# A change to a kernel

A Trainium2 kernel in Tile. Each change is traced through the code before it is run; then its result is given, and at the end why.

## The inputs

From the reference program:

~~~python
D_MODEL = 1024
BATCH = 1
SEQ = 512
DEPTH = 4
DEC_BATCH = 1
DEC_SEQ = 64
PAST_LEN = 128
CHUNK = 64
N_MIXERS = 3
N_RG = (DEPTH + 2) // 3
N_SWA = (DEPTH + 1) // 3
N_FOX = DEPTH // 3
D_FF = 4 * D_MODEL
HEAD_DIM = 64
N_HEADS = D_MODEL // HEAD_DIM
SWA_KV_HEADS = 4
SWA_GROUP = N_HEADS // SWA_KV_HEADS
WINDOW = 128
WIN_CHUNKS = WINDOW // CHUNK
FOX_Q_BLOCK = 128
LRU_WIDTH = D_MODEL
LRU_BLOCKS = 4
LRU_BLOCK_W = LRU_WIDTH // LRU_BLOCKS
CONV_WIDTH = 4
LRU_C = 8.0
N_BUCKETS = 32
MAX_DISTANCE = 128
ALPHA = (2.0 * DEPTH) ** 0.25
BETA = (8.0 * DEPTH) ** -0.25
LN_EPS = 1e-5
ATTN_SCALE = HEAD_DIM ** -0.5
kernel_name = "hybrid_streaming_encoder_step"
~~~

The reference program's inputs, by name, type and shape:

~~~text
x_prompt: float32 [1, 512, 1024]
x_sample: float32 [1, 64, 1024]
state_rg_conv: float32 [2, 1, 3, 1024]
state_rg_h: float32 [2, 1, 1024]
cache_swa_k: float32 [1, 1, 128, 4, 64]
cache_swa_v: float32 [1, 1, 128, 4, 64]
cache_fox_k: float32 [1, 1, 128, 16, 64]
cache_fox_v: float32 [1, 1, 128, 16, 64]
cache_fox_logf: float32 [1, 1, 128, 16]
ln_gain: float32 [4, 2, 1024]
ln_bias: float32 [4, 2, 1024]
ffn_w_up: float32 [4, 1024, 4096]
ffn_w_down: float32 [4, 4096, 1024]
rg_w_in: float32 [2, 1024, 2048]
rg_conv_w: float32 [2, 4, 1024]
rg_conv_b: float32 [2, 1024]
rg_gate_w: float32 [2, 4, 256, 512]
rg_gate_b: float32 [2, 4, 512]
rg_lambda: float32 [2, 1024]
rg_w_out: float32 [2, 1024, 1024]
swa_w_qkv: float32 [1, 1024, 1536]
swa_sinks: float32 [1, 16]
swa_w_out: float32 [1, 1024, 1024]
rel_bias_table: float32 [32, 16]
fox_w_in: float32 [1, 1024, 3088]
fox_b_f: float32 [1, 16]
fox_w_out: float32 [1, 1024, 1024]
~~~

## The kernel

This version passes the check below. Parts that the changes do not touch are left out, as marked.

~~~python
from contextlib import ExitStack
# ... lines 2 to 8 stand in the diff
ALU = mybir.AluOpType
PSUM = bass.MemoryType.PSUM
DRAM = bass.MemoryType.DRAM
P = 128
C = 8
TP = 512
TS = 64
T = TP + TS
NH = T // 2
RT = 580
SO = 515
SLOT = 584
# ... lines 21 to 26 left out
FREE = (AF.Copy, AF.Identity, AF.Square, AF.Relu)
# ... lines 28 to 30 left out
_n = 0
for _name, _w in (("lng", 64), ("lnb", 64), ("cw", 64), ("cb", 16), ("gbr", 16), ("gbi", 16),
                  ("lam", 16), ("h0", 16), ("cst", 48), ("sink", 24), ("bf", 16)):
    _cols[_name] = _n
    _n += _w
NPAR = _n
# ... lines 37 to 58 left out
SIDX = {n: i for i, n in enumerate(SLICES)}
class Load:
    RATE = {"vector": (1.4, 105), "scalar": (1.02, 110), "gpsimd": (2.5, 120)}
    LAT = 150.0
    def __init__(self):
        self.now = 0.0
        self.t = {n: 0.0 for n in self.RATE}
        self.dma = [0.0, 0.0, 0.0]
        self.written, self.used = {}, {}
        self.func = None
    def cost(self, name, n):
        a, b = self.RATE[name]
        return a * n + b
    def pick(self, n, *names):
        return min(names, key=lambda e: max(self.t[e], self.now) + self.cost(e, n))
    def region(self, x):
        s, ap = x.offset, x.ap
        if x.space != DRAM:
            s, ap = s % ap[0][0], ap[1:]
        runs = [(s, s + 1)]
        for d, n in reversed(ap):
            lo, hi = runs[0][0], runs[-1][1]
            if d == 0 or n == 1:
                continue
            if len(runs) == 1 and d <= hi - lo or n * len(runs) > 16:
                runs = [(lo, hi + d * (n - 1))]
            else:
                runs = [(p + d * i, q + d * i) for i in range(n) for p, q in runs]
        return x.tensor.name, runs
    def ready(self, *xs, by=None):
        t = 0.0
        for x in xs:
            k, runs = self.region(x)
            for lo, hi in runs:
                t = max([t] + [w + (e != by) * self.LAT for a, b, w, e in self.written.get(k, ()) if a < hi and lo < b])
        return t
    def account(self, outs, ins, t, e=None):
        for x in ins:
            k = x.tensor.name
            self.used[k] = max(self.used.get(k, 0.0), t)
        for x in outs:
            k, runs = self.region(x)
            w = self.written.get(k, [])
            for lo, hi in runs:
                w = [v for v in w if v[0] < lo or v[1] > hi]
            self.written[k] = w + [(lo, hi, t, e) for lo, hi in runs]
    def reuse(self, old, new):
# ... lines 106 to 121 stand in the diff
            else:
                c = load.cost(name, n) + (5.4 * n if op == "reciprocal" else 0.0) + 95.0 * (len(outs) - 1)
                if name == "scalar" and a[1] not in FREE and a[1] != load.func:
# ... lines 125 to 135 stand in the diff
        for x in out.shape:
            n *= x
        d[0] = max(d[0], load.ready(src, out)) + 60.0
# ... lines 139 to 151 stand in the diff
        self.at = self.out = None
class Net:
    def __init__(self, ctx, tc, a):
        self.tc, self.nc, self.a = tc, Core(tc.nc), a
# ... lines 156 to 163 stand in the diff
        self.tacc = 0.0
        self.pint, self.rot, self.nrot = PINT, ROT, 0
        self.ndma = self.nsplit = self.npe = 0
        self.pend, self.lows = [], []
        self.wst, self.wt, self.turns = {}, {}, {}
    def nm(self, n):
        self.uid += 1
        return f"{n}_{self.uid}"
    def slot(self, n, dt=F32, shape=None):
        return self.sb.tile(shape or [P, SLOT], dt, name=self.nm(n), tag="slot", bufs=self.nslot)
    def half(self, n, dt=F32):
        return self.sb.tile([P, NH + 4], dt, name=self.nm(n), tag="half", bufs=12)
    def tiny(self, n):
        return self.sb.tile([P, 8], F32, name=self.nm(n), tag="tiny", bufs=14)
    def psum(self, tag):
        old = self.turns.get(tag, [])[-2:]
        if len(old) == 2:
            for o in list(self.pend):
                if o.out is None and any(isinstance(x, bass.AP) and x.tensor.name == old[0].tensor.name for x in o.on):
                    self.force(o)
        return self.turn(self.ps.tile([P, 512], F32, name=self.nm(tag), tag=tag, bufs=2), tag, 2)
    def turn(self, t, tag, n):
        h = self.turns.setdefault(tag, [])
        self.load.reuse(h[-n] if len(h) >= n else None, t)
        h.append(t)
        return t
    def pmain(self):
        self.nrot += 1
        return self.psum(self.rot[self.nrot % len(self.rot)])
    paux = pmain
    def par(self, name, i=0, w=1):
# ... lines 195 to 201 stand in the diff
        t = self.turn(self.sb.tile([P, 1024], F32, name=self.nm("ws"), tag="ws", bufs=STG), "ws", STG)
        n = 1024 // parts
        for k in range(parts):
            self.nc.sync.dma_start(t[:, n * k:n * k + n], self.a["w"][self.todo[i]][:, n * k:n * k + n])
            if k < parts - 1:
                yield
        self.wst[i] = t
        self.ndma += 1
    def op(self, f, engines, n, on=(), due=0.0):
        o = Op(f, engines, n, on, due)
        self.pend.append(o)
        self.pend.sort(key=lambda o: o.due)
# ... lines 214 to 220 stand in the diff
                self.force(d)
        if o.out is None:
            self.emit(o)
    def since(self, o):
        if o.at is None:
            if any(isinstance(d, Op) and d.out is None for d in o.on):
                return None
            o.at = self.load.ready(*[x for d in o.on for x in (d.out if isinstance(d, Op) else (d,))])
        return o.at
    def react(self):
        ld = self.load
        while True:
            self.start_jobs()
            for o in self.pend:
                at = self.since(o)
                if at is None:
                    continue
                e = ld.pick(o.n, *o.engines)
                if ld.t[e] <= ld.now + self.horizon and at <= max(ld.t[e], ld.now) + self.slack:
                    self.emit(o)
# ... lines 241 to 245 left out
    def split_ops(self, i, k, f, on, due, engines=DP, read=None):
        e = {}
        def hi(eng):
# ... lines 249 to 251 left out
        def lo(eng):
            l = self.slot("wl", F32R)
            eng.tensor_tensor(l[:, :512], f(), e["h"][:, :512].bitcast(F32), op=ALU.subtract)
            self.wt.setdefault(i, {})[k] = (e["h"], l)
# ... lines 256 to 258 left out
        a = self.op(hi, ("scalar",), 512, on, due - 10)
        self.wops[i, k] = self.op(lo, engines, 512, [a], due)
# ... lines 261 to 266 left out
    def wsplit(self, i, k, engines=DP, due=0.0):
        self.readers.setdefault(i, 2)
        f = self.wst[i][:, 512 * k:512 * k + 512]
        self.split_ops(i, k, lambda: f, [f], due, engines, (i, 1))
    def wpair(self, i, k, due=0.0):
        self.readers.setdefault(i, 7)
        part = lambda n, q: self.wst[i + n][:, 512 * q:512 * q + 512]
        raw = self.sums.setdefault(i, {})
        def tt(n, x, y, op, due):
            on = [raw[v][0] if isinstance(v, int) else v for v in (x, y)]
            get = lambda v: raw[v][1]["t"][:, :512] if isinstance(v, int) else v
            e = {}
            def f(eng):
                e["t"] = self.slot("ss")
                eng.tensor_tensor(e["t"][:, :512], get(x), get(y), op=op)
                self.was_read(i, 2)
                return [e["t"][:, :512]]
            raw[n] = (self.op(f, self.DP, 512, on, due), e)
        if k == 5:
            tt(5, part(1, 0), part(1, 1), ALU.add, due - 30)
# ... lines 287 to 297 left out
    def plan(self):
        self.jobs, self.sums, i = [], {}, 0
        while i < len(self.todo):
            kind, l, m = SLICES[self.todo[i]]
# ... lines 302 to 307 left out
        self.jpos = {(i, k): n for n, (i, k, _) in enumerate(self.jobs)}
        self.njob = self.nused = 0
        self.wops, self.readers, self.dues = {}, {}, {}
    def load_more(self):
        while self.ndma < len(self.todo) and self.ndma < self.nsplit + STG:
            for _ in self.stage():
                pass
    def next_job(self):
        i, k, last = self.jobs[self.njob]
        assert last < self.ndma
        (self.wsplit if k < 2 and last == i else self.wpair)(i, k, due=self.due_of(self.njob))
        self.njob += 1
        return self.wops[i, k]
    def due_of(self, n):
        d = self.dues.get(self.jobs[n][:2])
        if d is None:
            d = self.npe + 24.0 * (n - self.nused)
        return d
    def start_jobs(self):
        self.load_more()
        while self.njob < len(self.jobs) and self.njob < self.nused + 2 * self.ring:
            i, k, last = self.jobs[self.njob]
            if last >= self.ndma or i >= self.cap:
                return
            self.next_job()
    def feed(self, upto=-1):
# ... lines 334 to 337 left out
        while True:
# ... lines 339 to 341 left out
            i, k, last = self.jobs[self.njob]
            if last >= self.ndma:
                assert self.njob > upto
                return
            if self.njob <= upto or i < self.cap and self.njob < self.nused + 2 * self.ring and (
                    self.njob < self.nused + 2 * self.near or self.njob < 24 or
                    n < 2 * self.burst and self.load.ready(self.wst[last]) <= self.load.now):
# ... lines 349 to 358 left out
    def piece(self, i, k):
        n = self.jpos[i, k]
        if self.reacting:
            while self.njob <= n:
                self.load_more()
                self.next_job()
            if self.wops[i, k].out is None:
                self.force(self.wops[i, k])
        elif k not in self.wt.get(i, ()):
            self.feed(n)
        return self.wt[i][k]
    def done(self, *names):
# ... lines 371 to 376 left out
    def task(self, g):
        self.bg.append(g)
    def later(self, f, *on):
        self.mid.append((self.load.ready(*on) + self.margin, f))
    margin = 100.0
    def pump(self, force=False):
        mid, self.mid = self.mid, []
        for t, f in mid:
            if force or t <= self.load.now:
                f()
            else:
                self.mid.append((t, f))
        for g in list(self.bg):
            try:
                next(g)
            except StopIteration:
                self.bg.remove(g)
    def drain(self, tasks=None):
        while any(g in self.bg for g in (tasks if tasks is not None else self.bg)):
            self.pump(True)
    def step(self, mms, n, evac, ps=None, start=True, stop=True, resume=False):
        nc = self.nc
        ps = self.pmain() if ps is None else ps
        last = len(mms) - 1
# ... lines 401 to 414 left out
    def wmm(self, w, js, rhs):
        out = []
        for j, (rh, rl) in zip(js, rhs):
            hi, lo = (x[j // 4][:, (j % 4) * P:(j % 4) * P + P] for x in w)
# ... lines 419 to 484 left out
    def ln_task(self, half, idx, final=False):
# ... lines 486 to 554 left out
    def res_evac(self, m, first, last, lnidx, final=False):
# ... lines 556 to 577 left out
    def out_evac(self, half, m, first, last, lnidx, ps, final=False):
# ... lines 579 to 584 left out
    def out_step(self, half, name, m, pairs, rhs, first, last, lnidx, final=False):
# ... lines 586 to 610 left out
    def ffn(self, i, final=False):
# ... lines 612 to 617 left out
        for b in range(4):
# ... lines 619 to 652 left out
                def f(half, ps):
                    x = {}
                    def u():
                        if "u" not in x:
                            x["u"] = self.half("u")[:, :NH]
                        return x["u"]
                    square(m, half, u, [ps[:, :NH]], lambda: ps[:, :NH])
                    if half == 1:
                        self.ndown += 1
                        if b == 0 and self.ndown % 2 == 0:
                            self.ring = self.ring_ffn - self.ndown // 2 * (self.ring_ffn - self.ring_str) / 4
# ... lines 664 to 667 left out
            def sums(m, half, x, y, op):
                e = {}
                def add(eng):
                    e["u"] = self.half("u")[:, :NH]
                    eng.tensor_tensor(e["u"], x[:, :NH], y.out[0], op=op)
                    return [e["u"]]
                square(m, half, lambda: e["u"], [self.op(add, ("vector",), NH, [x[:, :NH], y], -1.0)])
            def unit(g):
# ... lines 676 to 683 left out
                def run(p):
                    hi, lo = self.piece(i0, p)
                    mms = []
                    for j, (rh, rl) in enumerate(rhs_of[p]()):
                        wh, wl = (t[:, j * P:j * P + P] for t in (hi, lo))
                        mms += [(wh, rh), (wh, rl), (wl, rh)]
                    n = bank[p]
                    if p in (1, 2, 4, 5):
                        x[n] = self.pmain()
                    elif p == 6:
                        self.force(x[1])
                    elif p == 7:
                        self.force(x[6])
                    elif p == 3:
                        self.force(x[5])
                    def copy(eng):
                        v = self.half("v")[:, :NH]
                        eng.activation(v, x[n][:, :NH], AF.Copy)
                        return [v]
                    def evac(_):
                        if p in (1, 5, 4, 6):
                            x[p] = self.op(copy, ("scalar",), NH, [x[n][:, :NH]], -2.0)
                        elif p == 2:
                            sums(2 * g, 0, x["w"], x[1], ALU.add)
                        elif p == 7:
                            sums(2 * g + 1, 1, x["z"], x[5], ALU.add)
                            sums(2 * g + 1, 0, x["z"], x[4], ALU.subtract)
                        elif p == 3:
                            sums(2 * g, 1, x["y"], x[6], ALU.add)
                    self.step(mms, NH, evac, x[n], p in (1, 2, 4, 5), True, p in (3, 6, 7))
                    self.used(i0, p)
# ... lines 715 to 734 left out
            last = None
            for g in range(4):
                run = unit(g)
# ... lines 738 to 746 left out
                last = run
# ... lines 748 to 763 left out
            if b < 3:
                order = [(1, 0), (1, 1)] + [(h, m) for m in range(2, 8) for h in (0, 1)]
            else:
                order = [(0, m) for m in range(2, 8)] + [(1, m) for m in range(8)]
# ... lines 768 to 775 left out
    def ffn_order(self, i):
# ... lines 777 to 780 left out
        for b in range(4):
# ... lines 782 to 791 left out
            seq = [(0, 1), (0, 2), (0, 5), (0, 4), (0, 6)]
# ... lines 793 to 815 left out
    def split_out(self, name, rhs, lnidx, second):
        def run(half, kh, j):
            for mm in range(2):
                self.out_step(half, name(kh, j), 2 * j + mm, [(4 * mm + c, 4 * kh + c) for c in range(4)], rhs,
                              kh == 0, kh == 1, lnidx)
            if half == 1:
                self.done(name(kh, j))
# ... lines 823 to 836 left out
    def rglru(self, l, lnidx):
# ... lines 838 to 840 left out
        def conv(m):
# ... lines 842 to 850 left out
            h, lo = self.slot("ch", F32R), self.slot("cl", F32R)
# ... lines 852 to 862 left out
            def f(half, ps):
                if half == 0:
                    up[m] = self.slot("up")
                    nc.gpsimd.memset(up[m][:, 0:3], 0.0)
                    nc.gpsimd.tensor_copy(up[m][:, SO:SO + 3], self.par("cst", (l * 8 + m) * 3, 3))
                    nc.gpsimd.memset(up[m][:, SO + 3 + TS:SLOT], 0.0)
                    nc.scalar.activation(up[m][:, 3:3 + NH], ps[:, :NH], AF.Copy)
                else:
                    k = TP - NH
                    copy(up[m][:, 3 + NH:3 + TP], ps[:, :k], k)
                    copy(up[m][:, SO + 3:SO + 3 + TS], ps[:, k:NH], TS)
                    self.task(conv(m))
# ... lines 875 to 921 left out
            def f(half, ps):
                if half == 0:
                    G[m] = self.slot("G")
                copy(G[m][:, half * NH:(half + 1) * NH], ps[:, :NH], NH)
                if half == 1:
                    G2.add(m)
# ... lines 928 to 939 left out
        def late():
# ... lines 941 to 974 left out
        ps = []
# ... lines 976 to 1004 left out
    def setup(self, nslot, todo=None):
        nc = self.nc
        self.nslot = nslot
        self.todo = list(range(len(SLICES))) if todo is None else todo
# ... lines 1009 to 1021 left out
        self.acc = [None, None]
# ... lines 1023 to 1035 left out
        for _ in range(9):
# ... lines 1037 to 1040 left out
        for _ in first:
# ... lines 1042 to 1044 left out
        for _ in range(2):
# ... lines 1046 to 1093 left out
class Net2(Net):
# ... lines 1095 to 1104 left out
    def _att(self):
        self.vready = False
        while self.att_on or self.units or self.flight:
            new = self.units.pop(0) if self.units and self.vready else None
            old = self.flight
            at = lambda n: [u for age, u in old if age == n]
            if new:
                new["qk"]()
            for u in at(2):
                self.transp(u)
            for u in at(3):
                u["av"]()
            for u in at(1):
                u["sc"]()
            if new:
                new["mx"]()
            for u in at(2):
                self.tevac(u)
            for u in at(3):
# ... lines 1124 to 1129 left out
    def att_finish(self):
        self.att_on = False
        while self.units or self.flight:
# ... lines 1133 to 1135 left out
    def qk3x(self, items, start=True, stop=True):
        nc = self.nc
        for i, (a, b) in enumerate(((0, 0), (0, 1), (1, 0))):
            for out, q, k in items:
# ... lines 1140 to 1142 left out
        def f(half, ps):
            if half == 0:
                store[m] = (self.slot("qh", F32R), self.slot("ql", F32R))
            s = slice(half * NH, (half + 1) * NH)
            qh, ql = store[m]
            nc.scalar.activation(qh[:, s], ps[:, :NH], AF.Copy, scale=0.125)
            nc.vector.scalar_tensor_tensor(ql[:, s], ps[:, :NH], 0.125, qh[:, s].bitcast(F32), op0=ALU.mult,
                                           op1=ALU.subtract)
        return f
    def q_sample(self, q):
        nc = self.nc
        qs = self.sb.tile([P, 2, P], F32R, name=self.nm("qs"), tag="qs", bufs=2)
# ... lines 1155 to 1160 left out
    def split2(self, hi, lo, src, eng):
        nc = self.nc
        nc.scalar.activation(hi, src, AF.Copy)
        eng.tensor_tensor(lo, src, hi.bitcast(F32), op=ALU.subtract)
# ... lines 1165 to 1172 left out
    def wait_o(self, ps):
        for p in ps:
            while p not in self.O:
                self.pump(True)
    def transp(self, u):
        u["t"] = [self.psum("t") for _ in range(2)]
# ... lines 1179 to 1198 left out
    def bias_setup(self):
# ... lines 1200 to 1204 left out
        for _ in range(16):
            yield
        ps = self.paux()
# ... lines 1208 to 1216 left out
    def swa(self, lnidx):
# ... lines 1218 to 1222 left out
        kc = self.slot("kc", shape=[P, 2, P])
        nc.sync.dma_start(kc, self.a["skc"])
        kcs = self.slot("kcs", F32R, shape=[P, 2, 2, P])
        self.split2(kcs[:, 0], kcs[:, 1], kc, nc.vector)
        ko = self.slot("ko", shape=[P, 2, 256])
# ... lines 1228 to 1232 left out
            def f(half, ps):
                if half == 0:
                    Kt[g] = (self.slot("kh", F32R), self.slot("kl", F32R))
                s = slice(half * NH, (half + 1) * NH)
                kh, kl = Kt[g]
                nc.scalar.activation(kh[:, s], ps[:, :NH], AF.Copy)
                nc.vector.tensor_tensor(kl[:, s], ps[:, :NH], kh[:, s].bitcast(F32), op=ALU.subtract)
                if half == 1:
                    nc.scalar.activation(ko[:, g, 0:P], ps[:, 384 - NH:TP - NH], AF.Copy)
                    nc.scalar.activation(ko[:, g, P + 64:256], ps[:, TP - NH:NH], AF.Copy)
                    if g == 1:
                        nc.sync.dma_start(self.a["swk"], ko)
            return f
        def bias_load(p):
            bt = self.slot("bt", shape=[P, 2, 256])
# ... lines 1248 to 1256 left out
        def bias_band(p):
            bt = B[p][0]
            nc.gpsimd.tensor_tensor(bt, bt, band[:, :256].unsqueeze(1).to_broadcast([P, 2, 256]), op=ALU.add)
        def pair(p):
# ... lines 1261 to 1264 left out
            def unit(d):
                regions = [(0, 2, 128, 0, 256), (256, 3, 256, 0, 256)] if d else [(128, 0, 0, 128, 128), (256, 1, 0, 0, 256)]
                u = {"n": (512, 512)}
                ops = [(2 * h + i, h, r[0], r[4], r[3]) for h in range(2) for i, r in enumerate(regions)]
                if d == 0:
                    ops += [(4, 0, 0, P, None), (5, 1, 0, P, None)]
                n = len(ops)
                def qk():
# ... lines 1273 to 1276 left out
                    u["s"] = [self.psum("s") for _ in range(2)]
                    for col, b, k0, _, w in regions:
                        self.qk3x([(u["s"][h][:, col:col + w], [q[i][64 * h:64 * h + 64, P * b:P * b + P] for i in range(2)],
                                    [k[i][64 * h:64 * h + 64, k0:k0 + w] for i in range(2)]) for h in range(2)])
                    if d == 0:
                        qq = [x["qs"][:, i] for i in range(2)]
                        self.qk3x([(u["s"][0][:, 0:P], qq, [kcs[:, i, g] for i in range(2)])])
                        self.qk3x([(u["s"][1][:, 0:P], qq, [k[i][:, TP - 64:T] for i in range(2)])])
                def mx():
                    bt, bs = B[p]
                    mx, nm, es, den = (self.tiny(x) for x in ("mx", "nm", "es", "den"))
                    u["nm"] = nm
                    pt = [self.slot("pt", shape=[P, 512]) for _ in range(2)]
                    u.update(pt=pt, es=es, den=den)
# ... lines 1291 to 1297 stand in the diff
                    nc.vector.tensor_tensor(m4(es), m4(nm), sk, op=ALU.subtract)
                    if d == 0:
                        sks = nsk[:, 3 * p + 2:3 * p + 3]
                        nc.vector.tensor_tensor(nm[:, 4:5], mx[:, 4:5], mx[:, 5:6], op=ALU.max)
                        nc.vector.scalar_tensor_tensor(nm[:, 4:5], nm[:, 4:5], -1.0, sks, op0=ALU.mult, op1=ALU.min)
                        nc.vector.tensor_tensor(es[:, 4:5], nm[:, 4:5], sks, op=ALU.subtract)
                def ex():
                    pt, nm, es, den = u["pt"], u["nm"], u["es"], u["den"]
                    for i, h, c, w, _ in ops:
                        o = pt[h][:, c:c + w]
                        nc.scalar.activation(o, o, AF.Exp, bias=nm[:, min(i, 4):min(i, 4) + 1], accum_out=den[:, i:i + 1])
                    ne = min(n, 5)
                    nc.scalar.activation(es[:, :ne], es[:, :ne], AF.Exp)
                def sc():
                    den, es = u["den"], u["es"]
                    ne = min(n, 5)
                    if d == 0:
                        nc.vector.tensor_tensor(den[:, 4:5], den[:, 4:5], den[:, 5:6], op=ALU.add)
                    nc.vector.tensor_tensor(den[:, :ne], den[:, :ne], es[:, :ne], op=ALU.add)
                    nc.vector.reciprocal(den[:, :ne], den[:, :ne])
                    for i, h, c, w, _ in ops:
                        self.scale(u, "p" if h else "v", h, c, w, min(i, 4))
                def av():
# ... lines 1321 to 1323 left out
                    for _, b, _, _, _ in regions:
                        js = [(1, 0)] if b == 0 else [(2 * (b % 2), b - 1), (2 * (b % 2) + 1, b)]
                        for i, (j, t) in enumerate(js):
# ... lines 1327 to 1335 left out
                u.update(qk=qk, mx=mx, ex=ex, sc=sc, av=av)
# ... lines 1337 to 1341 left out
        for m in range(8):
# ... lines 1343 to 1346 left out
            qi.append((("sq", 0, m), ev))
        vt = [self.slot("v", shape=[P, 2, 256]) for _ in range(3)]
# ... lines 1349 to 1365 left out
        for half in range(2):
# ... lines 1367 to 1375 left out
            else:
# ... lines 1377 to 1381 left out
                self.done(("sv", 0, 0), ("sv", 0, 1))
# ... lines 1383 to 1387 left out
    def fox(self, lnidx):
# ... lines 1389 to 1412 left out
        def fev(t, ps):
            nc.vector.tensor_tensor(zt[:, 16 * t:16 * t + 16], ps[:, 256:272], self.par("bf", 0, 16), op=ALU.add)
            if t == 4:
                self.task(ftask())
        def ftask():
# ... lines 1418 to 1425 left out
            for _ in self.log1p(a_, a_, t1_, t2_):
                pass
# ... lines 1428 to 1434 left out
            while not f:
# ... lines 1436 to 1439 left out
            sc = lambda o, d, i: nc.vector.tensor_tensor_scan(o, one[:16, :d.shape[1]], d, i, op0=ALU.mult, op1=ALU.add)
# ... lines 1441 to 1446 left out
            for src, c0, n in ((cc, 0, T), (cs, T, 256)):
                hi, lo = self.slot("fh", F32R), self.slot("fl", F32R)
                self.split2(hi[:16, :n], lo[:16, :n], src[:16, :n], nc.vector)
                nc.sync.dma_start(crow[:, 0, c0:c0 + n], hi[:16, :n].bitcast(F32))
                nc.sync.dma_start(crow[:, 1, c0:c0 + n], lo[:16, :n].bitcast(F32))
            prep(0)
            for _ in range(5):
# ... lines 1454 to 1458 left out
            def f(half, ps):
                if half == 0:
                    Kt[m] = (self.slot("kh", F32R), self.slot("kl", F32R))
                    kf[0] = self.slot("kf")
                s = slice(half * NH, (half + 1) * NH)
                kh, kl = Kt[m]
                nc.scalar.activation(kh[:, s], ps[:, :NH], AF.Copy)
                nc.vector.tensor_copy(kf[0][:, s], ps[:, :NH])
                nc.gpsimd.tensor_tensor(kl[:, s], kf[0][:, s], kh[:, s].bitcast(F32), op=ALU.subtract)
                if half == 1:
                    nc.sync.dma_start(self.a["fxk"][:, m, :], kf[0][:, :T])
            return f
        def cache(p):
            kc[p] = self.half("kc")
            nc.sync.dma_start(kc[p][:, :P], self.a["fkc"][:, p])
            VC[p] = self.sb.tile([P, P], F32, name=self.nm("vc"), tag="vc", bufs=3)
# ... lines 1475 to 1494 left out
        def pair(p):
            q, k = Q[p], Kt[p]
            x = {}
            def unit(blocks, sample):
# ... lines 1499 to 1503 left out
                ops = [(2 * i + h, h, r[1], r[2]) for i, r in enumerate(regs) for h in range(2)]
# ... lines 1505 to 1531 left out
                def mx():
# ... lines 1533 to 1538 left out
                def ex():
                    pt, nm, den = u["pt"], u["nm"], u["den"]
                    for i, h, c0, w in ops:
                        nc.scalar.activation(pt[h][:, c0:c0 + w], u["s"][h][:, c0:c0 + w], AF.Exp, bias=nm[:, i:i + 1],
                                             accum_out=den[:, i:i + 1])
# ... lines 1544 to 1572 left out
            def f(half, ps):
                self.q_evac(Q, m)(half, ps)
                if half == 1:
                    pair(m)
            return f
        def vproj(g, ts=range(5)):
            n = 2 if g else 4
            ws = [self.weight(("fv", g, j)) for j in range(n)]
            if ts[0] == 0:
                vt = [self.slot("v", shape=[P, 2, 256]) for _ in range(3)]
# ... lines 1583 to 1600 left out
            if t == 4:
                self.done(*(("fv", g, j) for j in range(n)))
# ... lines 1603 to 1625 left out
def _tiles(w, k0, nk, m0, nm):
    import numpy as np
# ... lines 1628 to 1631 left out
def pack(inp):
    import numpy as np
    g = {k: np.asarray(v) for k, v in inp.items()}
    cols = lambda heads, w: np.concatenate([np.arange(h * w, h * w + w) for h in heads])
    perm = cols(_pair_heads(), 64)
# ... lines 1637 to 1641 left out
    vf = np.zeros((1024, 512), fox.dtype)
# ... lines 1643 to 1645 left out
    W = np.empty((len(SLICES), P, 1024), fox.dtype)
    for i, (kind, l, m) in enumerate(SLICES):
# ... lines 1648 to 1675 left out
    fm = lambda x: np.ascontiguousarray(x.reshape(x.shape[0], C, P).transpose(2, 1, 0))
    chan = lambda v: np.ascontiguousarray(v.reshape(-1, C, P).transpose(2, 0, 1)).reshape(P, -1)
    x = np.concatenate([g["x_prompt"][0], g["x_sample"][0]], 0)
    prm = np.zeros((P, NPAR), x.dtype)
    def put(name, v):
        prm[:v.shape[0], _cols[name]:_cols[name] + v.shape[1]] = v
# ... lines 1682 to 1710 left out
    return {
        "w": W, "x": fm(x), "prm": prm, "ident": np.eye(P, dtype=np.float32), "band": band, "caus": caus,
# ... lines 1713 to 1719 left out
OUTS = {"y": (P, C, T), "rgc": (P, 2, C, 6), "rgh": (P, 2, C, 2), "swk": (P, 2, 256), "swv": (256, 256),
        "fxk": (P, C, T), "fxv": (T, 1024), "fxf": (16, T)}
def unpack(r):
    import numpy as np
    tok = lambda a: np.ascontiguousarray(a.transpose(2, 1, 0)).reshape(a.shape[2], C * P)
# ... lines 1725 to 1737 left out
def program(tc, a):
    with ExitStack() as ctx:
        ctx.enter_context(tc.manual_schedule())
        n = Net2(ctx, tc, a)
        n.setup(66)
        n.rglru(0, 0)
        n.task(n.bias_setup())
        n.ffn(0)
        n.swa(2)
        n.ffn(1)
        n.fox(4)
        n.ffn(2)
        n.rglru(1, 6)
# ... lines 1751 to 1756 stand in the diff
    from concourse.bass_utils import run_bass_kernel_spmd as _run
    nc = _bacc.Bacc("TRN2", target_bir_lowering=False, num_devices=1)
    arrays = pack(inputs)
    a = {n: nc.dram_tensor(n, v.shape, mybir.dt.from_np(v.dtype), kind="ExternalInput").ap() for n, v in arrays.items()}
    outs = {n: nc.dram_tensor("o_" + n, s, F32, kind="ExternalOutput").ap() for n, s in OUTS.items()}
    with _tile.TileContext(nc) as tc:
        program(tc, {**a, **outs})
    r = _run(nc, [arrays], core_ids=[0])
    return unpack({n: r.results[0]["o_" + n] for n in OUTS})
~~~

## The check

Each version is built for the chip and then run in the instruction-level simulator with its race detector on. The run must end, and the outputs must be finite and agree with the reference within bounds. A version can fail by a data race, a semaphore race, a deadlock, NaN or inf, wrong values, a read of memory that it has not written, or a refusal by the build. The simulator fills memory that was never written with NaN and refuses most reads of bytes that still belong to an earlier tile. Tile gives a tile its slot at its first write; tiles of one tag take their slots in the order in which the code first writes them, while other ready work may be reordered; a deadlock over slots is found when the kernel is built.

## Change 1, to the kernel above

~~~diff
--- before.py
+++ after.py
@@ -2,7 +2,7 @@
 import concourse.bass as bass
 import concourse.tile as tile
 from concourse import mybir
-from concourse._compat import with_exitstack
+from concourse.tensor_handle import PSumTensorHandle, SBTensorHandle
 F32 = mybir.dt.float32
 F32R = mybir.dt.float32r
 AF = mybir.ActivationFunctionType
@@ -106,16 +106,17 @@
         if old is not None:
             self.written[new.tensor.name] = [(0, 1 << 30, max(self.used.get(old.tensor.name, 0.0), self.ready(old)), None)]
 class Engine:
-    def __init__(self, nc, load, name):
-        self._e, self._l, self._n = getattr(nc, name), load, name
+    def __init__(self, core, *names):
+        self._c, self._l, self._names = core, core.load, names
     def __getattr__(self, op):
-        f, load, name = getattr(self._e, op), self._l, self._n
+        core, load, names = self._c, self._l, self._names
         def call(out, *a, **k):
             outs = [out] + [v for n, v in k.items() if n == "accum_out"]
             ins = [x for x in list(a) + [v for n, v in k.items() if n != "accum_out"] if isinstance(x, bass.AP)]
             n = 1
             for x in (ins[0] if op == "tensor_reduce" else out).shape[1:]:
                 n *= x
+            name = names[0] if len(names) == 1 else load.pick(n, *names)
             dep = load.ready(*ins, out, by=name)
             if name == "tensor":
                 end = load.now = max(load.now, dep) + n / 2.4 * (1 if a[0].dtype == F32R or op == "transpose" else 4) + 11.5
@@ -125,11 +126,11 @@
                     load.func, c = a[1], c + 1283.0
                 end = load.t[name] = max(load.t[name], dep) + c
             load.account(outs, ins, end, name)
-            return f(out, *a, **k)
+            core.plan.add([(e, op) for e in names], out, a, k, outs, ins, n)
         return call
 class Queue:
-    def __init__(self, nc, load):
-        self._e, self._l = nc.sync, load
+    def __init__(self, core):
+        self._c, self._l = core, core.load
     def dma_start(self, out, src):
         load, d = self._l, self._l.dma
         n = 4
@@ -139,13 +140,266 @@
         d[1] = max(d[0], d[1]) + 475.0
         d[2] = max(d[2], d[1] + 650.0) + n / 360.0
         load.account([out], [src], d[2] + 1000.0)
-        return self._e.dma_start(out, src)
+        self._c.plan.add([("sync", "dma_start")], out, (src,), {}, [out], [src], n)
 class Core:
     def __init__(self, nc):
-        self.load = Load()
+        self.load, self.plan = Load(), Plan(nc)
         for n in ("tensor", "vector", "scalar", "gpsimd"):
-            setattr(self, n, Engine(nc, self.load, n))
-        self.sync = Queue(nc, self.load)
+            setattr(self, n, Engine(self, n))
+        self.sync = Queue(self)
+    def any(self, *names):
+        return Engine(self, *names)
+class Tile:
+    def __init__(self, pool, shape, dt, name, tag, bufs):
+        self.pool, self.shape, self.dt, self.name, self.tag, self.bufs = pool, shape, dt, name, tag, bufs
+        self.real, self.ops, self.left, self.idx, self.last = None, [], 0, 0, None
+    def get(self):
+        if self.real is None:
+            self.real = self.pool.tile(self.shape, self.dt, name=self.name, tag=self.tag, bufs=self.bufs)
+        return self.real
+class Pool:
+    def __init__(self, pool, plan, handle):
+        self.pool, self.plan, self.handle = pool, plan, handle
+    def tile(self, shape, dt, name, tag, bufs):
+        self.plan.tile(Tile(self.pool, shape, dt, name, tag, bufs))
+        return self.handle(name=name, shape=shape, dtype=dt).ap()
+class Item:
+    __slots__ = ("alts", "out", "a", "k", "n", "pe", "pred", "succ", "tiles", "late", "at", "wait", "end", "seq", "func", "r32", "cols")
+class Plan:
+    LAT = {"tensor": 230.0, "vector": 110.0, "scalar": 110.0, "gpsimd": 130.0, "sync": 0.0}
+    AHEAD = 48
+    def __init__(self, nc):
+        self.nc, self.items, self.tiles, self.tags, self.acc = nc, [], {}, {}, {}
+    def tile(self, t):
+        self.tags.setdefault(t.tag, []).append(t)
+        self.tiles[t.name] = t
+    def region(self, x):
+        s, ap = x.offset, x.ap
+        p0, p1 = 0, 1
+        if x.space != DRAM:
+            p0 = s // ap[0][0]
+            p1 = p0 + ap[0][1]
+        return p0, p1, Load.region(None, x)[1]
+    def add(self, alts, out, a, k, outs, ins, n):
+        o = Item()
+        o.alts, o.out, o.a, o.k, o.n, o.seq = alts, out, a, k, n, len(self.items)
+        o.pe = alts[0][0] == "tensor"
+        o.pred, o.succ, o.tiles = set(), [], []
+        o.at = o.end = None
+        o.func = a[1] if alts[0][0] == "scalar" and a[1] not in FREE else None
+        o.r32 = o.pe and (a[0].dtype == F32R or alts[0][1] == "transpose")
+        o.cols = a[0].shape[-1] if o.pe else 0
+        rw = [(x, False) for x in ins] + [(x, True) for x in outs]
+        if o.pe and k.get("start") is False:
+            rw.append((out, False))
+        for x, w in rw:
+            name = x.tensor.name
+            t = self.tiles.get(name)
+            if t is not None and t not in o.tiles:
+                o.tiles.append(t)
+                t.ops.append(o)
+                t.left += 1
+            p0, p1, runs = self.region(x)
+            rec = self.acc.setdefault(name, [])
+            keep = []
+            for r in rec:
+                q0, q1, lo, hi, other, ow = r
+                if other is not o and (w or ow) and p0 < q1 and q0 < p1 and any(l < hi and lo < h for l, h in runs):
+                    o.pred.add(other)
+                    if w and p0 <= q0 and q1 <= p1 and any(l <= lo and hi <= h for l, h in runs):
+                        continue
+                keep.append(r)
+            self.acc[name] = keep + [(p0, p1, l, h, o, w) for l, h in runs]
+        if o.pe:
+            t = self.tiles[out.tensor.name]
+            if t.last is not None:
+                o.pred.add(t.last)
+            t.last = o
+        self.items.append(o)
+    def cost(self, o, alt):
+        e, op = alt
+        n = o.n
+        if e == "tensor":
+            return max(n / 2.4 + 11.5, 110.0 if o.cols > 64 else 56.0) if o.r32 else max(4 * n / 2.4, 4 * 27.0) + 11.5
+        if e == "scalar":
+            return 1.02 * n + 110.0 + (95.0 if "accum_out" in o.k else 0.0)
+        if e == "gpsimd":
+            return 2.5 * n + 120.0 if op == "tensor_tensor" else 1.2 * n + 100.0
+        if e == "sync":
+            return 60.0
+        if op == "scalar_tensor_tensor":
+            return 1.85 * n + 90.0
+        return (6.8 if op == "reciprocal" else 1.35) * n + 100.0
+    def lat(self, p, o):
+        e, f = p.alts[0][0], o.alts[0][0]
+        return 0.0 if e == f == "tensor" else 40.0 if e == f else self.LAT[e]
+    def run(self):
+        items = self.items
+        for g, q in self.tags.items():
+            self.tags[g] = q = sorted((t for t in q if t.ops), key=lambda t: t.ops[0].seq)
+            for i, t in enumerate(q):
+                t.idx = i
+        for o in items:
+            o.wait = len(o.pred)
+            for p in o.pred:
+                p.succ.append(o)
+        extra = {}
+        for q in self.tags.values():
+            for t in q:
+                if t.idx >= t.bufs and t.ops:
+                    u = q[t.idx - t.bufs]
+                    for x in u.ops:
+                        if x.seq < t.ops[0].seq:
+                            extra.setdefault(x, []).append(t.ops[0])
+        clock = 0.0
+        nominal = {}
+        for o in items:
+            if o.pe:
+                nominal[o] = clock
+                clock += self.cost(o, o.alts[0])
+        for o in reversed(items):
+            c = min(self.cost(o, x) for x in o.alts)
+            if o.alts[0][0] == "sync":
+                c += 2600.0 + o.n / 360.0
+            late = nominal[o] if o.pe else clock + 20000.0 + 0.001 * o.seq
+            for x in o.succ + extra.get(o, []):
+                if not o.pe:
+                    late = min(late, x.late - self.lat(o, x) - c)
+            o.late = late
+        self.simulate()
+    def simulate(self):
+        import heapq
+        from bisect import bisect_left
+        names = ("tensor", "scalar", "vector", "gpsimd", "sync")
+        free = {n: 0.0 for n in names}
+        cand = {n: [] for n in names}
+        func = [None]
+        dma = [0.0, 0.0]
+        room = {g: q[0].bufs for g, q in self.tags.items()}
+        todo = {g: [t.idx for t in q] for g, q in self.tags.items()}
+        heap = [(0.0, 0, None)]
+        count = 1
+        pes = [o for o in self.items if o.pe]
+        head = 0
+        done = set()
+        def offer(o):
+            for e, _ in o.alts:
+                cand[e].append(o)
+        def gets(o):
+            for t in o.tiles:
+                if t.left > 0 and t.tag_free:
+                    g = todo[t.tag]
+                    if room[t.tag] < 1 + bisect_left(g, t.idx):
+                        return False
+            return True
+        for q in self.tags.values():
+            for t in q:
+                t.tag_free = True
+        for o in self.items:
+            o.at = 0.0
+            if not o.wait:
+                offer(o)
+        order = []
+        left = len(self.items)
+        while left:
+            now, _, rel = heapq.heappop(heap)
+            if rel is not None:
+                room[rel] += 1
+            while heap and heap[0][0] <= now:
+                _, _, rel = heapq.heappop(heap)
+                if rel is not None:
+                    room[rel] += 1
+            again = True
+            while again:
+                again = False
+                for e in names:
+                    if free[e] > now:
+                        continue
+                    best, key = None, None
+                    soon = None
+                    if e == "tensor":
+                        while head < len(pes) and pes[head].end is not None:
+                            head += 1
+                        last = pes[min(head + self.AHEAD, len(pes)) - 1].seq if head < len(pes) else -1
+                    for o in cand[e]:
+                        if e == "tensor" and o.seq > last:
+                            continue
+                        if o.at > now:
+                            soon = o.at if soon is None else min(soon, o.at)
+                            continue
+                        k = (o.late + (1500.0 if o.func and o.func != func[0] else 0.0), o.seq)
+                        if (key is None or k < key) and gets(o):
+                            best, key = o, k
+                    if best is None:
+                        if soon is not None:
+                            heapq.heappush(heap, (soon, count, None))
+                            count += 1
+                        continue
+                    o = best
+                    alt = next(x for x in o.alts if x[0] == e)
+                    c = self.cost(o, alt)
+                    if len(o.alts) > 1 and e == "gpsimd":
+                        v = max(free["vector"], now) + self.cost(o, o.alts[0])
+                        for x in cand["vector"]:
+                            if x is not o and x.at <= now and x.late <= o.late and gets(x):
+                                v += self.cost(x, x.alts[0])
+                        if v <= now + c:
+                            soon = max(free["vector"], now + 50.0)
+                            heapq.heappush(heap, (soon, count, None))
+                            count += 1
+                            continue
+                    if o.func and o.func != func[0]:
+                        func[0] = o.func
+                        c += 1283.0
+                    o.alts = [alt]
+                    end = now + c
+                    free[e] = end
+                    if e == "sync":
+                        dma[0] = max(now + 60.0, dma[0]) + 475.0
+                        dma[1] = max(dma[1], dma[0] + 650.0) + o.n / 330.0
+                        end = dma[1] + 1000.0
+                    o.end = end
+                    order.append(o)
+                    left -= 1
+                    for n in names:
+                        if o in cand[n]:
+                            cand[n].remove(o)
+                    for t in o.tiles:
+                        if t.tag_free:
+                            t.tag_free = False
+                            room[t.tag] -= 1
+                            todo[t.tag].remove(t.idx)
+                            t.until = 0.0
+                        t.left -= 1
+                        t.until = max(t.until, end + self.LAT[e])
+                        if not t.left:
+                            heapq.heappush(heap, (t.until, count, t.tag))
+                            count += 1
+                    for x in o.succ:
+                        x.wait -= 1
+                        x.at = max(x.at, end + self.lat(o, x))
+                        if not x.wait:
+                            offer(x)
+                    heapq.heappush(heap, (free[e], count, None))
+                    count += 1
+                    again = True
+            assert heap or not left, "no engine can go on"
+        self.order = order
+        for o in order:
+            self.emit(o)
+    def emit(self, o):
+        def real(x):
+            if not isinstance(x, bass.AP):
+                return x
+            t = self.tiles.get(x.tensor.name)
+            if t is None:
+                return x
+            r = t.get()
+            if x.dtype != r.dtype:
+                r = r.bitcast(x.dtype)
+            return bass.AP(tensor=r.tensor, offset=x.offset, ap=x.ap)
+        e, op = o.alts[0]
+        getattr(getattr(self.nc, e), op)(real(o.out), *[real(x) for x in o.a], **{n: real(x) for n, x in o.k.items()})
 class Op:
     def __init__(self, f, engines, n, on, due):
         self.f, self.engines, self.n, self.on, self.due = f, engines, n, on, due
@@ -156,8 +410,8 @@
         self.load = self.nc.load
         pool = lambda n, **k: ctx.enter_context(tc.tile_pool(name=n, bufs=1, **k))
         self.per = pool("per")
-        self.sb = pool("sb")
-        self.ps = pool("ps", space=PSUM)
+        self.sb = Pool(pool("sb"), self.nc.plan, SBTensorHandle)
+        self.ps = Pool(pool("ps", space=PSUM), self.nc.plan, PSumTensorHandle)
         self.dr = pool("dr", space=DRAM)
         self.uid = 0
         self.bg, self.mid = [], []
@@ -195,7 +449,7 @@
         c = _cols[name] + i
         return self.prm[:, c:c + w]
     def pick(self, n, *names):
-        return getattr(self.nc, self.load.pick(n, *names))
+        return self.nc.any(*names)
     ring, cap = 6, 10 ** 6
     def stage(self, parts=1):
         i = self.ndma
@@ -214,7 +468,7 @@
         return o
     def emit(self, o):
         self.pend.remove(o)
-        o.out = o.f(self.pick(o.n, *o.engines))
+        o.out = o.f(self.nc.any(*o.engines))
     def force(self, o):
         for d in o.on:
             if isinstance(d, Op) and d.out is None:
@@ -1291,7 +1545,7 @@
                     for i, h, c, w, bc in ops:
                         bb = bs[:, P * h:P * h + P] if bc is None else bt[:, h, bc:bc + w]
                         nc.vector.tensor_tensor_reduce(pt[h][:, c:c + w], u["s"][h][:, c:c + w], bb, 1.0, NEG,
-                                                       ALU.add, ALU.max, mx[:, i:i + 1])
+                                                       ALU.add, ALU.max, accum_out=mx[:, i:i + 1])
                     sk = nsk[:, 3 * p:3 * p + 2].unsqueeze(2).to_broadcast([P, 2, 2])
                     m4 = lambda t: t[:, 0:4].rearrange("p (h b) -> p h b", b=2)
                     nc.vector.scalar_tensor_tensor(m4(nm), m4(mx), -1.0, sk, op0=ALU.mult, op1=ALU.min)
@@ -1751,6 +2005,7 @@
         n.states()
         n.ffn(3, final=True)
         n.finish()
+        n.nc.plan.run()
 def kernel(**inputs):
     import concourse.bacc as _bacc
     import concourse.tile as _tile
~~~

### Trace

**Step 1. The diff, hunk by hunk.**
- Import: `with_exitstack` gives way to `PSumTensorHandle, SBTensorHandle`.
- `Engine`: no longer calls the builder; it records `core.plan.add(...)`, possibly with several engines.
- `Queue`: the same for DMA.
- `Core`: owns a `Plan`; gains `any`.
- New `Tile`, `Pool`, `Item`, `Plan`: stand-in handles, a dependence graph, a list schedule, late emission. They touch the tags "slot", "half", "tiny", "ws", "qs", "vc", "kcs", the PSUM tags and all operands.
- `Net.__init__`: `sb` and `ps` are wrapped; `per` and `dr` stay real.
- `pick` and `emit` return `nc.any(...)`.
- `mx()`: the maximum column is now `accum_out=`.
- `program`: `n.nc.plan.run()` after `finish()`.

**Step 2. Is everything emitted, once, inside the schedule?** `run()` stands at the level of `n.finish()`, inside the `ExitStack`. `simulate` counts `left = len(self.items)`, appends each chosen item to `order`, removes it from every `cand[n]`, and emits `order`. An item with alternatives ("vector", "gpsimd") sits in two lists, and `if o in cand[n]: cand[n].remove(o)` takes it from both. No duplicate arises.

**Step 3. Are reads ordered after writes?** `add` lists `ins` as reads and `outs` as writes. In `wsplit`, `hi` is item A, writing h[0:512); `lo` is B, reading h and writing l. The bitcast read is looked up by `x.tensor.name`; the record (0, 128, 0, 512, A, True) overlaps, so A is in B.pred, provided the bitcast keeps the name. The printed code does not show the handle's bitcast. A later matmul reading h[:, 128:256) finds the same record. A read followed by a write is caught through `(w or ow)`.

**Step 4. Can dropping a record lose an edge?** A record is dropped only after `o.pred.add(other)` and only if the new write covers it. A third access to the dropped range meets o, and o waits for `other`. For strided patterns of more than 16 runs `Load.region` widens to the hull. With d=3, n=20 the hull is [0, 58), which may swallow a record the write does not touch; `other` has still become a predecessor, and later accesses there overlap the hull. Only surplus edges result.

**Step 5. Partitions.** For q[64:128, 128:256) in a 584-wide slot, the offset is 64*584+128 = 37504. Then p0 = 64, p1 = 128, and `s % 584` = 128. Both heads' halves are distinguished correctly. The stand-in and the real tile share their shape, so `bass.AP(tensor=r.tensor, offset=x.offset, ap=x.ap)` addresses the same bytes.

**Step 6. The maximum column.** Formerly `mx[:, i:i + 1]` was positional, hence in `ins`. In a graph that would count as a read, and the `scalar_tensor_tensor` reading `m4(mx)` could move ahead. The last hunk in `swa` closes that: `accum_out` goes to `outs`. For d=1, i=0..3 each write one column and `m4(mx)` covers 0..3, four predecessors. The `Exp` activations and their `den` columns use the same keyword. Other positional second outputs in left-out lines cannot be checked.

**Step 7. PSUM groups.** The PSUM page says `first_mm` clears the written bits over a whole bank × quadrants, so swapping two groups in one bank could destroy a sum. `t.last` chains every TensorE item on one output tile, in traced order. In `unit`, x[n] receives p=1 with start, is copied, and is then added to by a later p with start False. The copy is a reader of [0, 288), and the adding matmul writes it, so the edge copy → matmul exists. Two live tiles never share a bank, and the AHEAD=48 window reorders only among different tiles. Bank collisions between engines remain guarded by Tile's own tracking, since emission passes through it.

**Step 8. Slots.** Can emission exceed `bufs`? First use lowers `room` and removes `t.idx` from `todo`; the release enters the heap at `t.until`, at or after the last access. Since `order` grows in simulated time, a tile is first emitted only after enough earlier tiles have had all accesses emitted. With two PSUM buffers and tiles 0, 1, 2: tile 1 may start before 0 only if room 2 ≥ 1+1; afterwards room 1 remains for 0. Tile 2 then needs 1 ≥ 1+1 while 0 is waiting, which is refused. For one item with two new tiles of idx 5 and 6, idx 6 demands room 2, so the pair fits.

**Step 9. Can the planner or the real slots lock?** Take the earliest unemitted item. Its predecessors are emitted, and every lower-numbered tile of its tag has started. Any higher-numbered tile that started left room for it. Hence it gets a slot whenever the traced order itself fits. A subtlety: `accum_out` adds 95 ns per reduction to `load`, which can shift the traced order in `react` and `pump`, and so the peak over 66 slots. That peak cannot be formed from the printed lines. The real instructions follow one total order compatible with dependences and releases, so their waits point backwards.

**Step 10. Time and wake-ups.** If nothing is ready, `soon` is pushed; each issue pushes `free[e]`; a release is pushed too. The gpsimd deferral pushes `max(free["vector"], now + 50.0)`, so it is retried. Heap ties resolve on the distinct `count`. In the late pass, successors and `extra` items have larger seq, so `x.late` is set.

**Step 11. DMA and DRAM scratch.** `crow` is written from `hi`/`lo` and read back later. The DMA page says two DMAs on one queue are not ordered on completion. The plan keeps the write before the read by name, and Tile derives the wait from the emitted pair. The source tiles stay counted through `t.left`.

**Step 12. Engine legality.** Alternatives come from the same names as before, with the same `op`. PSUM-reading operations printed here name "scalar" or "vector" only; the `ql` and `kl` operations are unchanged. A left-out helper such as `copy` might compare the returned engine with `nc.scalar`, which `any` would break; its lines are absent, and no verdict rests on them.

**Step 13. Forecast.** No printed line yields a lost edge, a slot excess or an illegal operand. The riskiest new access is the late-bound operand of a reordered instruction, above all `mx` before `nm`, and it is closed by `accum_out=mx[:, i:i + 1]` with `outs` in `add`; bank grouping is closed by `t.last`. Remaining doubt lies in the shifted slot peak and the unseen helpers. The version is expected to pass.

Verdict before the run: it passes the check (chance of passing: 69 in 100).

### Result

The version passed the check. It also gave the right result on a Trainium2 chip.

## Why change 1 passed

A near version read memory that it had not written, or went out of bounds:

~~~text
RuntimeError: Attempt to read data for sbuf tensor mx_1334_98 (id: 21) accessed memory that's uninitialized
~~~

From that version to this one (the hunks that bear on the fault; 2 others are left out):

~~~diff
--- before.py
+++ after.py
@@ -153,5 +153,5 @@
     def __init__(self, pool, shape, dt, name, tag, bufs):
         self.pool, self.shape, self.dt, self.name, self.tag, self.bufs = pool, shape, dt, name, tag, bufs
-        self.real, self.ops, self.left, self.idx = None, [], 0, 0
+        self.real, self.ops, self.left, self.idx, self.last = None, [], 0, 0, None
     def get(self):
         if self.real is None:
@@ -168,5 +168,5 @@
 class Plan:
     LAT = {"tensor": 230.0, "vector": 110.0, "scalar": 110.0, "gpsimd": 130.0, "sync": 0.0}
-    AHEAD = 1
+    AHEAD = 48
     def __init__(self, nc):
         self.nc, self.items, self.tiles, self.tags, self.acc = nc, [], {}, {}, {}
@@ -211,4 +211,9 @@
                 keep.append(r)
             self.acc[name] = keep + [(p0, p1, l, h, o, w) for l, h in runs]
+        if o.pe:
+            t = self.tiles[out.tensor.name]
+            if t.last is not None:
+                o.pred.add(t.last)
+            t.last = o
         self.items.append(o)
     def cost(self, o, alt):
@@ -1550,5 +1546,5 @@
                         bb = bs[:, P * h:P * h + P] if bc is None else bt[:, h, bc:bc + w]
                         nc.vector.tensor_tensor_reduce(pt[h][:, c:c + w], u["s"][h][:, c:c + w], bb, 1.0, NEG,
-                                                       ALU.add, ALU.max, mx[:, i:i + 1])
+                                                       ALU.add, ALU.max, accum_out=mx[:, i:i + 1])
                     sk = nsk[:, 3 * p:3 * p + 2].unsqueeze(2).to_broadcast([P, 2, 2])
                     m4 = lambda t: t[:, 0:4].rearrange("p (h b) -> p h b", b=2)
~~~

The easiest break was a dependence missing from the new graph. Apart from the chain of TensorE items on one PSUM tile, `Plan.add` builds edges only from recorded reads and writes, and two reads give none: the test needs `(w or ow)`. The plan then issues whatever has no open predecessor, so a write booked as a read can fall behind its reader.

The near version passed `mx[:, i:i + 1]` positionally. `call` puts every positional AP after `out` into `ins`, so the maxima were reads of `mx`. The `scalar_tensor_tensor` that reads `m4(mx)` then had no edge from the reductions and could be emitted first. Its error names `mx_1334_98` as uninitialized, which fits. The message does not name the reader; likely it is that instruction or, for `d == 0`, the `tensor_tensor` on `mx[:, 4:5]`.

Here `accum_out=mx[:, i:i + 1]` enters `outs`, so each column is a write and its reader waits. The old kernel kept the positional form safely because `Engine` called the builder at once, in traced order.

The rule is the code's own booking of operands. The near version also had `AHEAD = 1`, which admits only the first unissued matmul; 48 lets matmuls pass each other, and `o.pred.add(t.last)` keeps those on one PSUM tile in order, which is enough for the PSUM page's `first_mm` rule: no other group's `first_mm` comes in the middle of a sum. No run of 48 without that chain is shown.

The trace in hindsight. The forecast was right. Step 6 decided it: it saw that the positional column would be booked as a read, and that `outs` restores the four edges for `d=1`. Step 7 gave the second real guard, the chain per PSUM tile. Step 1 has one slip: `emit` does not return `nc.any(...)` but passes it to `o.f`, which changes nothing in the argument. Step 3 rested on the left-out body of `hi`, step 7 on the left-out `bank`, step 11 on the unseen read of `crow`, and step 12 on the unseen `copy`, whose printed calls take `ps` and name no engine. The pass settles the doubts over the slot peak and the unseen helpers for this build. The trace named no second fault.

To carry over. When direct calls become a recorded and reordered graph, check for each instruction that every output, above all one passed positionally or as an accumulator, is booked as a write. If matmuls may pass each other, check also what keeps those on one PSUM tile in order.
